# A change to a kernel

A Trainium2 kernel in raw Bass. Each change is traced through the code before it is run; then its result is given, and at the end why.

## The inputs

From the reference program:

~~~python
D_MODEL = 1024
BATCH = 1
SEQ = 1024
DEPTH = 2
DEC_BATCH = 1
DEC_SEQ = 32
PAST_LEN = 512
CHUNK = 64
QBLOCK = 128
N_A = DEPTH // 2
N_B = DEPTH - N_A
H_A = 8
DK_A = D_MODEL // (2 * H_A)
DV_A = D_MODEL // H_A
QK_A = H_A * DK_A
V_A = H_A * DV_A
IN_A = 2 * QK_A + 2 * V_A + 2 * H_A
H_B = 8
HD_B = D_MODEL // (2 * H_B)
K_B = H_B * 2 * HD_B
V_B = H_B * 2 * HD_B
Q_B = H_B * 2 * HD_B
D_FF = 4 * D_MODEL
EPS = 1e-6
NEG_INF = -1e30
kernel_name = 'yoco_mlstm_diffattn_stream_step'
_drawn_inputs = setup_inputs
def setup_inputs(seed: int = 0) -> dict:
    key = jax.random.key(seed)
    ks = jax.random.split(key, 32)
    def nrm(k, shape, scale):
        return jax.random.normal(k, shape, jnp.float32) * scale
    return {
        'x_prompt': nrm(ks[0], (BATCH, SEQ, D_MODEL), 1.0),
        'x_sample': nrm(ks[1], (DEC_BATCH, DEC_SEQ, D_MODEL), 1.0),
        'cache_k': nrm(ks[2], (DEC_BATCH, PAST_LEN, H_B, 2, HD_B), 1.0),
        'cache_v': nrm(ks[3], (DEC_BATCH, PAST_LEN, H_B, 2 * HD_B), 1.0),
        'state_c': nrm(ks[4], (N_A, DEC_BATCH, H_A, DK_A, DV_A), 0.5),
        'state_n': nrm(ks[5], (N_A, DEC_BATCH, H_A, DK_A), 0.5),
        'state_m': nrm(ks[6], (N_A, DEC_BATCH, H_A), 1.0),
        'w_in_a': nrm(ks[7], (N_A, D_MODEL, IN_A), D_MODEL ** -0.5),
        'b_i_a': nrm(ks[8], (N_A, H_A), 0.1),
        'b_f_a': 3.0 + nrm(ks[9], (N_A, H_A), 0.5),
        'g_h_a': 1.0 + nrm(ks[10], (N_A, V_A), 0.02),
        'w_out_a': nrm(ks[11], (N_A, V_A, D_MODEL), V_A ** -0.5),
        'g_kv': 1.0 + nrm(ks[12], (D_MODEL,), 0.02),
        'w_kv': nrm(ks[13], (D_MODEL, K_B + V_B), D_MODEL ** -0.5),
        'w_q_b': nrm(ks[14], (N_B, D_MODEL, Q_B), D_MODEL ** -0.5),
        'lambda_q1': nrm(ks[15], (N_B, HD_B), 0.1),
        'lambda_k1': nrm(ks[16], (N_B, HD_B), 0.1),
        'lambda_q2': nrm(ks[17], (N_B, HD_B), 0.1),
        'lambda_k2': nrm(ks[18], (N_B, HD_B), 0.1),
        'g_sub_b': 1.0 + nrm(ks[19], (N_B, V_B), 0.02),
        'w_o_b': nrm(ks[20], (N_B, V_B, D_MODEL), V_B ** -0.5),
        'g_mix_pre': 1.0 + nrm(ks[21], (DEPTH, D_MODEL), 0.02),
        'g_mix_post': 1.0 + nrm(ks[22], (DEPTH, D_MODEL), 0.02),
        'g_ffn_pre': 1.0 + nrm(ks[23], (DEPTH, D_MODEL), 0.02),
        'g_ffn_post': 1.0 + nrm(ks[24], (DEPTH, D_MODEL), 0.02),
        'w_up': nrm(ks[25], (DEPTH, D_MODEL, D_FF), D_MODEL ** -0.5),
        'w_down': nrm(ks[26], (DEPTH, D_FF, D_MODEL), D_FF ** -0.5),
    }
def setup_inputs(seed=0):
    import zlib
    import numpy as np
    out = dict(_drawn_inputs(seed))
    spreads = {}
    factors = {'g_h_a': 3.607,
     'g_kv': 2.857,
     'lambda_k2': 3.9,
     'g_sub_b': 5.544,
     'g_mix_post': 2.903,
     'g_ffn_pre': 3.21,
     'g_ffn_post': 3.373}
    for name, (base, spread) in spreads.items():
        noise = np.random.default_rng([zlib.crc32(name.encode()), seed]).standard_normal(out[name].shape)
        drawn = base * np.exp(spread * noise) if base else spread * noise
        out[name] = __import__('jax').numpy.asarray(drawn.astype(out[name].dtype))
    for name, factor in factors.items():
        out[name] = (out[name] * factor).astype(out[name].dtype)
    return out
~~~

## The kernel

This version passes the check below. Parts that the changes do not touch are left out, as marked.

~~~python
from contextlib import ExitStack
import math
import concourse.bass as bass
from concourse import mybir
F32 = mybir.dt.float32
F32R = mybir.dt.float32r
ALU = mybir.AluOpType
ACT = mybir.ActivationFunctionType
AX = mybir.AxisListType.X
P = 128
D = 1024
KB = D // P
SEQ, DEC = 1024, 32
T = SEQ + DEC
NG = 3
G = T // NG
PAST = 512
H = 8
DK, DV = 64, 128
LC = 128
NT = SEQ // P
NCH = NT + 1
NPAIR = H // 2
# ... lines 24 to 50 left out
def stream_step(nc, x_prompt, x_sample, cache_k, cache_v, state_c, state_n, state_m, w_in, b_i, b_f, g_h, w_out,
# ... lines 52 to 54 left out
    with ExitStack() as ctx:
        def sb(name, shape, dt=F32, scope=ctx):
            return scope.enter_context(nc.sbuf_tensor(name, shape, dt))
        sems = {}
        def sem(name):
            if name not in sems:
                sems[name] = ctx.enter_context(nc.semaphore(name))
            return sems[name]
        X = sb("X", [P, KB, T])
        XH = sb("XH", [P, KB, T], F32R)
        XL = sb("XL", [P, KB, T], F32R)
        WR = sb("WR", [P, 2, D])
        WH = sb("WH", [P, 2, D], F32R)
        WL = sb("WL", [P, 2, D], F32R)
        RB = sb("RB", [P, T])
        STG = sb("STG", [P, 2, T])
        SQ = sb("SQ", [P, T])
        TV = sb("TV", [P, 3, NCH])
        ident = sb("ident", [P, P])
# ... lines 74 to 80 left out
        with ExitStack() as sc:
            VR = sb("VR", [P, 13, P], F32, sc)
            CK = sb("CK", [P, 4, P], F32, sc)
# ... lines 84 to 86 left out
            QL = sb("QL", [P, 2, T], F32R, sc)
            VH = sb("VH", [P, 13, P], F32R, sc)
# ... lines 89 to 91 left out
            TH = sb("TH", [P, 2, KB, P], F32R, sc)
            TL = sb("TL", [P, 2, KB, P], F32R, sc)
# ... lines 94 to 111 left out
        with ExitStack() as sc:
            WG = sb("WG", [P, KB, 16], F32, sc)
            WGH = sb("WGH", [P, KB, 40], F32R, sc)
            WGL = sb("WGL", [P, KB, 40], F32R, sc)
            RST = sb("RST", [H, T], F32, sc)
            gain_rows = sb("gain_rows", [len(GAINS) * KB, P], F32, sc)
            lam_in = sb("lam_in", [P, 4, DK], F32, sc)
            XT = sb("XT", [P, 4, D], F32, sc)
        with ExitStack() as sc:
            CH = sb("CH", [P, 2, 16, LC], F32, sc)
            RC = sb("RC", [H, 2, LC], F32, sc)
            KN = sb("KN", [P, 4 * P], F32, sc)
            VC = sb("VC", [P, H, DV + 1], F32, sc)
# ... lines 125 to 132 stand in the diff
            mask = sb("mask", [P, LC], F32, sc)
        SN = SQ[:, 0:H * DV].rearrange("p (h e) -> p h e", h=H)
        with ExitStack() as sc:
            OG = sb("OG", [P, 4, T], F32, sc)
        PS = ctx.enter_context(nc.psum_tensor("PS", [P, 8, 512], F32))
# ... lines 138 to 140 left out
        def grp(g):
            return slice(g * G, (g + 1) * G)
# ... lines 143 to 155 left out
        class Chunk:
            def __init__(self, i, m):
                self.n, self.par, self.half = 2 * i + m, m % 2, i + m // 2
                self.sample = isinstance(i, int) and self.n == NT
                self.L = DEC if self.sample else LC
                self.f = slice(0, self.L)
                self.cols = slice(SEQ, T) if self.sample else bass.ds(self.n * LC, LC)
# ... lines 163 to 168 stand in the diff
            def __init__(self, q, m):
                self.hp, self.i = (m % TPT) // (NT + 1), m % (NT + 1)
                self.n = TPT * q + m
                self.h = 2 * q + m // (NT + 1)
                self.par, self.slot = m % 2, m % 6
# ... lines 174 to 179 left out
                self.f = slice(0, self.L)
# ... lines 181 to 187 left out
            def turned(self, T4):
                out = []
                for b in range(0, len(self.blocks), 4):
                    w = min(4, len(self.blocks) - b)
                    if self.sample and b == 4:
                        out.append((PS[0:DEC, 5, 0:self.L], T4[0:DEC, self.par, 4, self.f]))
                    else:
                        out.append((PS[:, 4 + b // 4, 0:w * self.L].rearrange("p (t q) -> p t q", t=w),
                                    T4[:, self.par, b:b + w, self.f]))
                return out
            def number(self, c, w=1):
                return AS[self.f, self.slot, c:c + w]
# ... lines 200 to 210 left out
        def _(sp):
# ... lines 212 to 226 left out
            for j, v in enumerate([lq1, lk1, lq2, lk2]):
                sp.dma_start(lam_in[:, j, :], v.to_broadcast([P, DK])).then_inc(consts, 16)
# ... lines 229 to 264 left out
        def _(pe):
# ... lines 266 to 270 left out
            def unit(s, w_count, g0):
                pe.wait_ge(w_lo, w_count)
                for g in range(NG):
                    bank = PS[:, 3 * s + g, 0:G]
                    pe.wait_ge(bank_free, g0 + (g + 1))
                    for k in range(KB):
                        ws = slice(k * P, k * P + P)
                        mm = three(bank, WH[:, s, ws], WL[:, s, ws], XH[:, k, grp(g)], XL[:, k, grp(g)],
                                   k == 0, k == KB - 1)
                    mm.then_inc(mm_done, 1)
# ... lines 281 to 284 left out
            def first_pair(u0, g0, split, n=2):
                pe.wait_ge(w_lo, u0 + n)
                pe.wait_ge(bank_free, g0 + RING)
                for k in range(KB):
                    pe.wait_ge(sem("x_lo"), KB * SPLITS[split] + k + 1)
                    ws = slice(k * P, k * P + P)
                    for s in range(n):
                        for g in range(NG):
                            mm = three(PS[:, 3 * s + g, 0:G], WH[:, s, ws], WL[:, s, ws], XH[:, k, grp(g)],
                                       XL[:, k, grp(g)], k == 0, k == KB - 1)
                            if k == KB - 1:
                                mm.then_inc(mm_done, 1)
            def token_sums(name):
                pe.wait_ge(sem("sq_sum"), SUMS[name])
                for t in range(NCH):
                    L = P if t < NT else DEC
                    mm = pe.matmul(PS[0:L, 7, t:t + 1], SQ[:, t * P:t * P + L], ones[:, :], start=True, stop=True)
                mm.then_inc(sem("tok_sum"), 1)
            def spread_rms(name):
                n = NORMS[name]
                pe.wait_ge(sem("tok_pow"), n + 1)
                for t in range(NCH):
                    L = P if t < NT else DEC
                    if t == NT:
                        pe.wait_ge(sem("rb"), 3 * n + 1)
                    mm = pe.matmul(PS[:, 6 + t // 4 % 2, (t % 4) * P:(t % 4) * P + L],
                                   TV[0:L, 2, t:t + 1].to_broadcast([L, P]), ident[0:L, 0:L], start=True, stop=True)
                    if t % 4 == 3 or t == NT:
                        mm.then_inc(sem("tok_spread"), 1)
            barrier(pe, PH["load"])
            pe.wait_ge(sem("gains_in"), 16 * 7)
            pe.wait_ge(sem("ident"), 2)
            pe.transpose(PS[:, 7, 0:88], gain_rows[:, :], ident[0:88, 0:88]).then_inc(sem("gains_turned"), 1)
            with pe.Fori(0, NT // 4) as i:
                for j in range(4):
# ... lines 320 to 322 left out
                    for b in range(KB):
                        mm = pe.transpose(PS[:, 2 * (j % 2) + b // 4, (b % 4) * P:(b % 4) * P + P],
                                          XT[:, j, b * P:b * P + P], ident[:, :])
                    mm.then_inc(sem("x_turned"), 1)
# ... lines 327 to 329 left out
            for b in range(KB):
                mm = pe.transpose(PS[:, b // 4, (b % 4) * DEC:(b % 4 + 1) * DEC], XT[0:DEC, 0, b * P:b * P + P], ident[0:DEC, 0:DEC])
            mm.then_inc(sem("x_turned"), 1)
            pe.wait_ge(sem("wg_lo"), 1)
            for g in range(NG):
                pe.wait_ge(sem("x_lo0"), -(-(g + 1) * G // P))
                for k in range(KB):
                    mm = three(PS[0:40, 5 - g, 0:G], WGH[:, k, :], WGL[:, k, :], XH[:, k, grp(g)], XL[:, k, grp(g)],
                               k == 0, k == KB - 1)
                mm.then_inc(sem("gates_mm"), 1)
# ... lines 340 to 342 left out
            unit(1, 2, 3)
            dense(U_PROJ, G_PROJ, 16)
            unit(0, FILL0, 3 * (FILL0 - 1))
# ... lines 346 to 362 stand in the diff
                                   CH[r, C.par, h // 2, C.f], start=True, stop=True)
                mm.then_inc(sem("c_scores"), 1)
            def numerator(C):
                pe.wait_ge(sem("c_vc"), C.n + 1)
                pe.wait_ge(sem("c_vc2"), C.n + 1)
                pe.wait_ge(sem("c_cols"), C.n + 1)
                pe.wait_ge(sem("c_qi"), C.n + 1)
# ... lines 370 to 399 stand in the diff
                for h in range(H):
                    mm = pe.transpose(PS[:, 5 + h // 4, (h % 4) * C.L:(h % 4 + 1) * C.L], HN[C.f, h, :], ident[C.f, C.f])
                mm.then_inc(sem("c_hT"), 1)
            def fill(C, g):
                s = (C.par + 1) % 2
                pe.wait_ge(w_lo, C.n + (FILL0 + 1))
                pe.wait_ge(bank_free, 3 * C.n + (RING + 3 * FILL0 + g))
                for k in range(KB):
                    ws = slice(k * P, k * P + P)
                    mm = three(PS[:, 7, 0:G], WH[:, s, ws], WL[:, s, ws], XH[:, k, grp(g)], XL[:, k, grp(g)],
                               k == 0, k == KB - 1)
                mm.then_inc(mm_done, 1)
# ... lines 412 to 423 left out
            pe.sem_inc(sem("c_hT"), 1)
# ... lines 425 to 432 left out
            pe.wait_ge(sem("cs_in"), 64)
# ... lines 434 to 438 left out
            def boundary(name, u0, g0):
# ... lines 440 to 447 left out
            def mlp(l, u0, g0):
                def group(j, first=False):
                    for m in range(3 if first else 0, 4):
                        unit(m % 2, 8 * j + (u0 + m + 1), 36 * j + (g0 + 3 * m))
                    for d in range(4):
                        s = d % 2
                        pe.wait_ge(w_lo, 8 * j + (u0 + 5 + d))
                        for b in range(2):
                            for g in range(NG):
                                pe.wait_ge(bank_free, 36 * j + (g0 + 12 + 6 * d + 3 * b + g + 1))
                                for k in range(4):
# ... lines 459 to 461 left out
                                    mm = three(PS[:, 3 * b + g, 0:G], WH[:, s, ws], WL[:, s, ws],
                                               HH[:, k, grp(g)], HL[:, k, grp(g)], k == 0, k == 3)
                                mm.then_inc(mm_done, 1)
# ... lines 465 to 470 left out
            def rows_of(s, v3):
                pe.wait_ge(bank_free, RING + G_KV + 3 + v3)
                pe.wait_ge(sem("kv_rows"), v3)
                for t in range(NT):
                    mm = pe.transpose(PS[:, 6 + t // 4, (t % 4) * P:(t % 4) * P + P], STG[:, s, t * P:t * P + P],
                                      ident[:, :])
                    if t % 4 == 3:
                        mm.then_inc(sem("kv_turned"), 1)
                pe.wait_ge(sem("kv_rows"), v3 + 1)
                pe.transpose(PS[0:DEC, 6, 0:P], STG[:, s, SEQ:T], ident[:, :]).then_inc(sem("kv_turned"), 1)
# ... lines 481 to 487 left out
            def att_scores(t, first):
                for m in range(2):
# ... lines 490 to 499 left out
                    if t.sample:
                        if m == 0:
                            pe.wait_ge(sem("kc_lo"), t.h + 1)
                        pe.sem_inc(sem("sample_step"), 1)
                    for c in range(0, t.keys, 512):
# ... lines 505 to 509 left out
                        if not t.sample and c + w == t.keys:
                            pe.matmul(PS[t.f, t.bank(m, c), w - P:w], MA[r, :], MB[r, :], start=False, stop=False,
                                      skip_group_check=True)
                        pe.matmul(out, QH[r, t.hp, qs], kl, start=False, stop=False)
                        mm = pe.matmul(out, QL[r, t.hp, qs], kh, start=False, stop=True)
                    mm.then_inc(sem("a_scores"), 1)
            def att_turn(t):
                pe.wait_ge(sem("a_tlo"), t.n)
                pe.wait_ge(sem("a_comb"), t.n + 1)
                if t.sample:
                    pe.sem_inc(sem("sample_step"), 1)
                for b, K in t.blocks:
                    mm = pe.transpose(PS[0:K, 4 + b // 4, (b % 4) * t.L:(b % 4 + 1) * t.L],
                                      P0[t.f, t.par, b * P:b * P + K], ident[t.f, t.f])
                mm.then_inc(sem("a_turned"), 1)
            def att_values(t, first):
# ... lines 526 to 532 left out
                if t.sample:
                    pe.wait_ge(sem("vc_lo"), t.h + 1)
                    pe.sem_inc(sem("sample_step"), 1)
                for b, K in t.blocks:
                    k = slice(0, K)
                    mm = three(PS[t.f, 6, 0:P], TH[k, t.par, b, t.f], TL[k, t.par, b, t.f], VH[k, t.v0 + b, :],
                               VL[k, t.v0 + b, :], b == 0, b == len(t.blocks) - 1)
                mm.then_inc(sem("a_out"), 1)
            def att_out(t, end):
                pe.wait_ge(sem("a_oc"), t.n + (1 if end else 2))
                pe.wait_ge(sem("a_on"), t.n + 1)
                if t.sample:
                    pe.sem_inc(sem("sample_step"), 1)
                pe.transpose(PS[:, 6, P:P + t.L], ON[t.f, t.par, :], ident[t.f, t.f]).then_inc(sem("a_oT"), 1)
            def att_fill(q, t):
# ... lines 548 to 555 left out
                for k in range((i0 % 24) // 3, (i0 % 24) // 3 + 4):
                    ws = slice(k * P, k * P + P)
                    mm = three(PS[:, 7, 0:G], WH[:, s, ws], WL[:, s, ws], XH[:, k, grp(g)], XL[:, k, grp(g)],
                               k == 0, k == KB - 1)
                if i0 % 24 == 12:
                    mm.then_inc(mm_done, 1)
            def att_cache(q, t):
                pe.wait_ge(sem("ck_in"), 32 * q + (16 * t.hp + 16))
                pe.wait_ge(bank_free, 6 * q + (RING + G_Q + 3 * (t.hp + 1)))
                for b in range(4):
                    mm = pe.transpose(PS[:, 7, b * P:b * P + P], CK[:, b, :], ident[:, :])
                mm.then_inc(sem("a_ckT"), 1)
# ... lines 568 to 596 left out
            for t in range(NCH):
                L = P if t < NT else DEC
# ... lines 599 to 601 left out
                for b in range(KB):
                    mm = pe.transpose(PS[0:L, 2 * (t % 4) + b // 4, (b % 4) * P:(b % 4) * P + P],
                                      X[:, b, t * P:t * P + L], ident[:, :])
                mm.then_inc(sem("y_turned"), 1)
        @block.scalar
        def _(act):
            mm_done, bank_free, w_hi = sem("mm_done"), sem("bank_free"), sem("w_hi")
            def split_hi(s, u2, g):
# ... lines 610 to 612 left out
                act.activation(WH[:, s, :], WR[:, s, :], ACT.Copy).then_inc(w_hi, 1)
            def square(src, s, g):
                act.activation(STG[:, s, grp(g)], src, ACT.Square).then_inc(sem("squared"), 1)
            def take_rms(name):
                n = NORMS[name]
                for b, c in enumerate((slice(0, 512), slice(512, SEQ), slice(SEQ, T))):
                    act.wait_ge(sem("tok_spread"), 3 * n + b + 1)
                    act.activation(RB[:, c], PS[:, 6 + b % 2, 0:c.stop - c.start], ACT.Copy).then_inc(sem("rb"), 1)
            act.sem_inc(sem("x_cp_a"), 2)
            barrier(act, PH["load"])
            act.wait_ge(sem("gains_turned"), 1)
            act.activation(GN[:, :], PS[:, 7, 0:88], ACT.Copy).then_inc(sem("gains"), 1)
            def weights_hi():
# ... lines 626 to 628 left out
                act.activation(WGH[:, :, 0:8], WG[:, :, 0:8], ACT.Copy).then_inc(sem("wg_hi"), 1)
                act.activation(WGH[:, :, 32:40], WG[:, :, 8:16], ACT.Copy).then_inc(sem("wg_hi"), 1)
            def tile(t):
                return (slice(t * P, t * P + P), P) if t < NT else (slice(SEQ, T), DEC)
            def x_tile(t):
# ... lines 634 to 640 left out
                act.activation(X[:, 0:4, c], PS[:, 2 * (t % 2), 0:4 * L].rearrange("p (b t) -> p b t", b=4), ACT.Copy)\
                    .then_inc(sem("x_cp_a"), 1)
            def x_hi(t):
                c, L = tile(t)
                act.wait_ge(sem("x_scaled"), t + 1)
                act.activation(XH[:, :, c], XG[:, t % 2, :, 0:L], ACT.Copy).then_inc(sem("x_hi0"), 1)
# ... lines 647 to 676 left out
            act.dma_start(gate_s.rearrange("r h t -> h r t"), rows[0:H, 0:2, :]).then_inc(sem("gate_st"), 16)
            act.dma_start(m_prompt[0].rearrange("b h -> h b"), rows[0:H, R_M, SEQ - 1:SEQ]).then_inc(sem("m_st"), 16)
            act.dma_start(m_sample[0].rearrange("b h -> h b"), rows[0:H, R_M, T - 1:T]).then_inc(sem("m_st"), 16)
            act.wait_ge(sem("cs_zero"), 1)
# ... lines 681 to 689 stand in the diff
                    stored_unit(i, s, 6 * i + 3 * s, proj_s[2 * i + s])
            def load_qkv(C):
                act.dma_start(CH[:, C.par, :, C.f], proj_s[0:16, :, C.cols].rearrange("b p t -> p b t"))\
                    .then_inc(sem(f"ch_in{C.par}"), 16)
            def load_exponents(C):
                act.dma_start(DT[:, :, C.f], gate_s[0][:, C.cols].unsqueeze(0).to_broadcast([P, H, C.L]))\
                    .then_inc(sem("dt_in"), 16)
            def load_inter(C):
                for a in range(2):
                    act.dma_start(QI[64 * a:64 * a + 64, :, C.f],
                                  gate_s[1].rearrange("(p a) t -> a p t", a=2)[a][:, C.cols].unsqueeze(0)
                                  .to_broadcast([64, NPAIR, C.L])).then_inc(sem("qi_in"), 16)
            def load_rows(C):
                act.dma_start(RC[:, :, C.f], rows[0:H, 2:4, C.cols]).then_inc(sem("rc_in"), 16)
# ... lines 704 to 712 left out
            def chunk_in(C):
                act.wait_ge(sem("c_turned"), C.n + 1)
                act.activation(KN[C.f, :], PS[C.f, 6, :], ACT.Copy, scale=K_SCALE).then_inc(sem("c_kn"), 1)
                act.activation(VC[C.f, 0:4, 0:DV], PS[C.f, 0, :].rearrange("p (h e) -> p h e", h=4), ACT.Copy)\
# ... lines 717 to 719 left out
                for h in range(H):
                    act.activation(DT[C.f, h, C.f], DT[C.f, h, C.f], ACT.Exp, bias=MS[C.f, C.par, 0, h:h + 1])\
                        .then_inc(sem("c_dt"), 1)
# ... lines 723 to 732 stand in the diff
                load_exponents(N)
                if N2 is not None:
                    act.wait_ge(sem("c_scores"), C.n + 1)
# ... lines 736 to 738 left out
                load_inter(N)
                chunk_in(N)
                if N2 is not None:
# ... lines 742 to 748 stand in the diff
                for m in range(2):
                    step(Chunk(i, m), Chunk(i, m + 1), Chunk(i, m + 2), True)
            step(Chunk(NT // 2 - 1, 0), Chunk(NT // 2 - 1, 1), Chunk(NT // 2, 0), True)
            step(Chunk(NT // 2 - 1, 1), Chunk(NT // 2, 0), None, False)
# ... lines 753 to 761 stand in the diff
            act.wait_ge(sem("c_qi"), NT + 1)
            act.wait_ge(sem("c_scores"), NT + 1)
            act.wait_ge(sem("stg0"), 16 * 12)
            act.wait_ge(sem("stg1"), 16 * 12)
# ... lines 766 to 779 stand in the diff
                    if ahead:
                        split_hi(1 - s, i + (u0 // 2 + s), 6 * i + (g0 + 3 * s))
                    for g in range(NG):
# ... lines 783 to 790 left out
            act.wait_ge(sem("st_out"), 128)
            act.wait_ge(sem("m_st"), 32)
            def boundary(name, pre, u0, g0):
                if pre:
                    split_hi(1, u0 // 2, g0)
                take_rms(name + "y")
                if pre:
                    for k in range(KB):
                        act.wait_ge(sem("x_new"), KB * BOUNDS[name] + k + 1)
                        act.activation(XH[:, k, :], X[:, k, :], ACT.Copy, scale=gcol(pre, k)).then_inc(sem("x_hi"), 1)
# ... lines 801 to 804 left out
                    if name in RAW_PAIR:
                        split_hi(0, u0 // 2 + 1, g0 + 3)
                        split_hi(1, u0 // 2 + 1, g0 + 6)
                    take_rms(name + "x")
            def mlp(l, u0, g0):
                def group(j, first=False, last=False):
                    for m in range(4):
                        if not (first and m < 3):
                            split_hi((m + 1) % 2, 4 * j + (u0 // 2 + (m + 1) // 2), 36 * j + (g0 + 3 * m))
# ... lines 814 to 838 left out
            def kv_unit(i, s, h, dp, ds_, keys, behind_split=None):
# ... lines 840 to 846 left out
                for b in range(2):
                    act.wait_ge(sem("kv_turned"), 6 * i + (3 * s + b + 1))
                    act.activation(OT[:, s, 4 * b:4 * b + 4, :], PS[:, 6 + b, :].rearrange("p (t c) -> p t c", t=4),
                                   ACT.Copy).then_inc(sem("kv_rows"), 1)
                act.wait_ge(sem("kv_turned"), 6 * i + (3 * s + 3))
                act.activation(OT[0:DEC, s, NT, :], PS[0:DEC, 6, 0:P], ACT.Copy).then_inc(sem("kv_rows"), 1)
# ... lines 853 to 863 left out
            def queries_in(blocks):
                for k in blocks:
                    act.activation(XH[:, k, :], X[:, k, :], ACT.Copy, scale=gcol("mix_pre1", k)).then_inc(sem("x_hi"), 1)
# ... lines 867 to 884 left out
            def split_k(h1, a_scores):
# ... lines 886 to 888 left out
                act.activation(KH[:, 0:SEQ], KR[:, 0:SEQ], ACT.Copy).then_inc(sem("k_hi"), 1)
            def split_q(h, s, g):
                act.wait_ge(bank_free, 3 * h + (RING + G_Q + g + 1))
                act.activation(QH[:, s, grp(g)], QR[:, grp(g)], ACT.Copy).then_inc(sem("q_hi"), 1)
            def att_extras(q, t, first, last):
                h, more = t.h, not (last and t.hp == 1)
                if t.i == 0:
# ... lines 896 to 898 left out
                    act.activation(KH[:, SEQ:SCOL], PS[:, 7, :], ACT.Copy).then_inc(sem("kc_hi"), 1)
                    split_hi(t.hp, q + (U_Q // 2 + 1), 6 * q + (G_Q + 3 * (t.hp + 1)))
                if t.i == 1:
# ... lines 902 to 904 left out
                    act.activation(VH[:, 0:NT, :], VR[:, 0:NT, :], ACT.Copy).then_inc(sem("v_hi"), 1)
# ... lines 906 to 909 left out
                if t.i == 3:
# ... lines 911 to 915 left out
                    act.activation(VH[0:DEC, NT + 4, :], VR[0:DEC, NT + 4, :], ACT.Copy).then_inc(sem("vc_hi"), 1)
# ... lines 917 to 942 left out
            def att_exp(t, m, first):
# ... lines 944 to 949 left out
                act.activation(dst, t.score(m), ACT.Exp, bias=t.number(m),
                               accum_out=t.number(4 + m)).then_inc(sem("a_exp"), 1)
# ... lines 952 to 993 left out
            act.wait_ge(sem("a_otc"), TPT * NPAIR)
            act.activation(XH[:, KB - 1, :], OTS, ACT.Copy, scale=gcol("sub", KB - 1)).then_inc(sem("x_hi"), 1)
# ... lines 996 to 999 left out
            for t in range(NCH):
                act.wait_ge(sem("y_turned"), t + 1)
                act.activation(y_half(t, 0), PS[0:P if t < NT else DEC, 2 * (t % 4), :], ACT.Copy).then_inc(sem("y_out_a"), 1)
        @block.vector
        def _(dve):
# ... lines 1005 to 1008 left out
            def add_square(s, g, n):
                dve.wait_ge(sem("squared"), n)
                dve.tensor_tensor(SQ[:, grp(g)], SQ[:, grp(g)], STG[:, s, grp(g)], ALU.add).then_inc(sem("sq_sum"), 1)
            def token_rms(name):
# ... lines 1013 to 1017 left out
                else:
                    dve.wait_ge(sem("x_sumsq"), NCH)
                    dve.sem_inc(sem("tok_var"), 1)
                dve.wait_ge(sem("tok_var"), 2 * n + 1)
                dve.tensor_scalar(TV[:, 1, :], TV[:, 0, :], 1.0 / D, EPS, ALU.mult, ALU.add).then_inc(sem("tok_var"), 1)
            def x_lo(k, gain, name):
# ... lines 1024 to 1029 left out
                dve.scalar_tensor_tensor(XL[:, k, :], src, gcol(gain, k), XH[:, k, :].bitcast(F32),
                                         ALU.mult, ALU.subtract).then_inc(sem("x_lo"), 1)
# ... lines 1032 to 1036 left out
            dve.sem_inc(bank_free, RING)
            dve.sem_inc(sem("x_cp_d"), 2)
# ... lines 1039 to 1048 left out
            def x_tile(t):
# ... lines 1050 to 1056 left out
                dve.tensor_tensor(XG[:, t % 2, :, 0:L], X[:, :, c], GN[:, g0:g0 + KB].unsqueeze(2).to_broadcast([P, KB, L]),
                                  ALU.mult).then_inc(sem("x_scaled"), 1)
# ... lines 1059 to 1108 left out
            gl(dve.tensor_scalar(li, li, bg[:, 0:1], None, ALU.add))
            gl(dve.tensor_scalar(lf, lf, bg[:, 1:2], None, ALU.add))
            gl(dve.tensor_scalar(gg, lf, -1.0, None, ALU.mult))
            dve.tensor_tensor(tmp, lf, gg, ALU.max).then_inc(sem("g_abs"), 1)
            dve.wait_ge(sem("g_exp"), 1)
            dve.tensor_scalar(tmp, tmp, 1.0, None, ALU.add).then_inc(sem("g_one"), 1)
# ... lines 1115 to 1118 left out
            gl(dve.tensor_tensor_scan(fc, RST[:, :], lf, 0.0, ALU.mult, ALU.add))
            gl(dve.tensor_tensor_scan(rows[0:H, R_M, 0:SEQ], rows[0:H, R_LF, 0:SEQ], rows[0:H, R_LI, 0:SEQ], 0.0,
                                      ALU.add, ALU.max))
            dve.tensor_tensor_scan(rows[0:H, R_M, SEQ:T], rows[0:H, R_LF, SEQ:T], rows[0:H, R_LI, SEQ:T], bg[:, 2:3],
                                   ALU.add, ALU.max).then_inc(sem("g_m"), 1)
# ... lines 1124 to 1127 left out
            gl(dve.tensor_tensor(gg, li, fc, ALU.subtract))
            gl(dve.tensor_tensor(u_, fc, m_, ALU.subtract))
            dve.tensor_tensor(rows[0:H, R_INTER, 0:SEQ].rearrange("h (c t) -> h c t", c=NT),
                              rows[0:H, R_U, 0:SEQ].rearrange("h (c t) -> h c t", c=NT),
# ... lines 1132 to 1141 stand in the diff
                    proj_unit(i, s, 6 * i + 3 * s, 16 * i)
            proj_unit(8, 0, 48, 16 * 8)
            def masked(C):
                dve.wait_ge(sem("dt_in"), 16 * C.n + 16)
                dve.wait_ge(sem("sel"), 2)
                dve.tensor_tensor(DT[C.f, :, C.f], DT[C.f, :, C.f], mask[C.f, C.f].unsqueeze(1).to_broadcast([C.L, H, C.L]),
                                  ALU.add).then_inc(sem("c_masked"), 1)
            def inter(C):
                dve.wait_ge(sem("qi_in"), 32 * C.n + 32)
                dve.wait_ge(sem(f"ch_in{C.par}"), 16 * C.half + 16)
                dve.tensor_copy(DEC4[:, :], QI[:, :, C.L - 1]).then_inc(sem("c_dec"), 1)
                dve.wait_ge(sem("c_dec"), C.n + 1)
# ... lines 1154 to 1160 stand in the diff
            def weighted(C):
                dve.wait_ge(sem("c_scores"), C.n + 1)
                dve.wait_ge(sem("c_dt"), 8 * C.n + 8)
                for a in range(2):
                    dve.scalar_tensor_tensor(SD[C.f, a:H:2, C.f], PS[C.f, 3 + a, 0:4 * C.L].rearrange("p (h t) -> p h t", h=4),
                                             K_SCALE, DT[C.f, a:H:2, C.f], ALU.mult, ALU.mult).then_inc(sem("c_sd"), 1)
                dve.wait_ge(sem("c_kn"), C.n + 1)
                k3 = KN[C.f, :].rearrange("p (h d) -> p h d", h=H)
                dve.tensor_tensor(k3, k3, DT[C.f, :, C.L - 1:C.L].to_broadcast([C.L, H, DK]), ALU.mult)\
                    .then_inc(sem("c_kw"), 1)
            def cl(C, k, ins):
# ... lines 1172 to 1196 stand in the diff
                cl(C, 5, dve.tensor_tensor(C.number(5), C.number(3), C.number(3), ALU.mult))
                cl(C, 6, dve.tensor_tensor(C.number(5), C.number(5), C.number(4), ALU.mult))
                cl(C, 7, dve.tensor_scalar(C.number(5), C.number(5), 1.0 / DV, EPS, ALU.mult, ALU.add))
            def normed(C):
                dve.wait_ge(sem("c_pow"), C.n + 1)
                cl(C, 8, dve.tensor_tensor(C.number(7), C.number(6), C.number(3), ALU.mult))
                dve.tensor_tensor(HN[C.f, :, :], HN[C.f, :, :], C.number(7).unsqueeze(2).to_broadcast([C.L, H, DV]),
                                  ALU.mult).then_inc(sem("c_hs"), 1)
            def output(C):
                dve.wait_ge(sem("c_hT"), C.n + 2)
                dve.tensor_copy(Y[:, :, C.cols].rearrange("p (b h) t -> p b h t", b=2),
                                PS[:, 5:7, 0:4 * C.L].rearrange("p b (h t) -> p b h t", h=4)).then_inc(sem("c_y"), 1)
            def take_o(C, g):
                s = (C.par + 1) % 2
                if g == 0:
                    dve.wait_ge(sem(f"stg{s}"), 16 * C.half + 16 * (8 + C.par))
                dve.wait_ge(mm_done, 3 * C.n + (3 * FILL0 + g + 1))
                dve.tensor_tensor(STG[:, s, grp(g)], PS[:, 7, 0:G], RB[:, grp(g)], ALU.mult).then_inc(bank_free, 1)
            def step(C, N, filled):
# ... lines 1216 to 1228 left out
                if filled:
                    take_o(C, 2)
                    split_lo((C.par + 1) % 2, C.n + (FILL0 + 3))
# ... lines 1232 to 1247 left out
            for k in range(KB):
                if k == 0:
                    dve.wait_ge(sem("c_y"), NCH + 2)
# ... lines 1251 to 1273 left out
            def boundary(name, post, pre, u0=None, g0=None):
# ... lines 1275 to 1278 left out
                for k in range(KB):
                    if k < POOL_Y:
                        dve.tensor_tensor(Y[:, k, :], Y[:, k, :], RB[:, :], ALU.mult).then_inc(sem("y_scaled_d"), 1)
# ... lines 1282 to 1299 left out
            def mlp(l, u0, g0):
                def group(j, first=False, last=False):
# ... lines 1302 to 1308 left out
                    for m in range(4):
                        if not (first and m < 3):
                            split_lo((m + 1) % 2, 8 * j + (u0 + m + 2))
                        for g in range(NG):
# ... lines 1313 to 1320 left out
                            dve.scalar_tensor_tensor(MT[:, n % 2, :], PS[:, 3 * (m % 2) + g, 0:G], 0.0, RB[:, grp(g)],
                                                     ALU.max, ALU.mult).then_inc(bank_free, 1)
# ... lines 1323 to 1328 left out
                    for d in range(4):
                        if not (last and l == 1 and d == 3):
                            split_lo((d + 1) % 2, 8 * j + (u0 + d + 6))
                        for b in range(2):
                            for g in range(NG):
# ... lines 1334 to 1336 left out
                                dve.tensor_tensor(y, y, PS[:, 3 * b + g, 0:G], ALU.add).then_inc(bank_free, 1)
# ... lines 1338 to 1467 left out
            pool.memset(ident[:, :], 0.0).then_inc(sem("ident"), 1)
            pool.wait_ge(sem("ident"), 1)
            pool.affine_select(out=ident[:, :], in_=ident[:, :], compare_op=ALU.not_equal, fill=1.0, base=0,
                               pattern=[[-1, P]], channel_multiplier=1).then_inc(sem("ident"), 1)
# ... lines 1472 to 1578 left out
~~~

## The check

Each version is built for the chip and then run in the instruction-level simulator with its race detector on. The run must end, and the outputs must be finite and agree with the reference within bounds. A version can fail by a data race, a semaphore race, a deadlock, NaN or inf, wrong values, a read of memory that it has not written, or a refusal by the build. The simulator fills memory that was never written with NaN and refuses most reads of bytes that still belong to an earlier tile.

## Change 1, to the kernel above

~~~diff
--- before.py
+++ after.py
@@ -125,8 +125,8 @@
             DT = sb("DT", [P, H, LC], F32, sc)
             SD = sb("SD", [P, H, LC], F32, sc)
             QI = sb("QI", [P, NPAIR, LC], F32, sc)
-            CB = sb("CB", [P, NPAIR, 2, DV + 1], F32, sc)
-            CS = sb("CS", [P, NPAIR, 2, DV + 1], F32, sc)
+            CB = sb("CB", [P, NPAIR, DV + 1], F32, sc)
+            CS = sb("CS", [P, NPAIR, DV + 1], F32, sc)
             HN = sb("HN", [P, H, DV], F32, sc)
             MS = sb("MS", [P, 2, 8, H], F32, sc)
             DEC4 = sb("DEC4", [P, NPAIR], F32, sc)
@@ -163,6 +163,9 @@
                 self.state = CS if self.sample else CB
             def number(self, c):
                 return MS[self.f, self.par, c, :]
+            def summed(self, h, w=DV + 1):
+                o = (h // 2 if h < 6 else h % 2) * (DV + 1)
+                return PS[self.f, h % 2 if h < 6 else 2, o:o + w]
         FILL0 = U_PROJ + 17
         TPT = 2 * (NT + 1)
         class Tile:
@@ -346,17 +349,17 @@
             def turn_in(C):
                 pe.wait_ge(sem(f"ch_in{C.par}"), 16 * C.half + 16)
                 pe.wait_ge(sem("rc_in"), 16 * C.n + 16)
-                pe.wait_ge(sem("c_hn"), 2 * C.n + 2)
-                pe.wait_ge(sem("c_qn"), C.n + 1)
+                pe.wait_ge(sem("c_hn"), 3 * C.n + 3)
+                pe.wait_ge(sem("c_qn"), 3 * C.n + 3)
                 pe.wait_ge(sem("c_y"), C.n + 1)
                 for b in range(4):
                     pe.transpose(PS[C.f, 6, b * P:b * P + P], CH[:, C.par, 4 + b, C.f], ident[:, :])
                 for b in range(H):
                     pe.transpose(PS[C.f, b // 4, (b % 4) * P:(b % 4) * P + P], CH[:, C.par, 8 + b, C.f], ident[:, :])
-                pe.transpose(PS[C.f, 2, 0:H], RC[:, 0, C.f], ident[0:H, 0:H])
-                pe.transpose(PS[C.f, 2, H:2 * H], RC[:, 1, C.f], ident[0:H, 0:H]).then_inc(sem("c_turned"), 1)
+                pe.transpose(PS[C.f, 2, 496:496 + H], RC[:, 0, C.f], ident[0:H, 0:H])
+                pe.transpose(PS[C.f, 2, 496 + H:512], RC[:, 1, C.f], ident[0:H, 0:H]).then_inc(sem("c_turned"), 1)
             def scores(C):
-                pe.wait_ge(sem("c_upd"), 5 * C.n + 5)
+                pe.wait_ge(sem("c_upd"), 4 * C.n + 4)
                 for h in range(H):
                     r = slice(64 * (h % 2), 64 * (h % 2) + 64)
                     mm = pe.matmul(PS[C.f, 3 + h % 2, (h // 2) * C.L:(h // 2 + 1) * C.L], CH[r, C.par, 4 + h // 2, C.f],
@@ -370,30 +373,30 @@
                 pe.wait_ge(sem("c_sd"), 2 * C.n + 2)
                 S = C.state
                 for p in range(NPAIR):
-                    b, o = p // 2, 256 * (p % 2)
-                    pe.matmul(PS[C.f, b, o:o + 256], QI[:, p, C.f], S[:, p, :, 0:DV], start=True, stop=False,
-                              skip_group_check=True)
-                    pe.matmul(PS[C.f, 2, 2 * p:2 * p + 2], QI[:, p, C.f], S[:, p, :, DV], start=True, stop=False,
-                              skip_group_check=True)
                     for a in range(2):
-                        h = 2 * p + a
-                        pe.matmul(PS[C.f, b, o + a * P:o + a * P + P], SD[C.f, h, C.f], VC[C.f, h, 0:DV],
+                        r = slice(64 * a, 64 * a + 64)
+                        pe.matmul(C.summed(2 * p + a), QI[r, p, C.f], S[r, p, :], start=True, stop=False,
+                                  skip_group_check=True)
+                        if p == NPAIR - 1:
+                            mm = pe.matmul(C.summed(2 * p + a), SD[C.f, 2 * p + a, C.f], VC[C.f, 2 * p + a, :],
+                                           start=False, stop=True, skip_group_check=True)
+                    for a in range(2 if p < NPAIR - 1 else 0):
+                        pe.matmul(C.summed(2 * p + a), SD[C.f, 2 * p + a, C.f], VC[C.f, 2 * p + a, :],
                                   start=False, stop=True, skip_group_check=True)
-                        mm = pe.matmul(PS[C.f, 2, h:h + 1], SD[C.f, h, C.f], VC[C.f, h, DV:DV + 1],
-                                       start=False, stop=True, skip_group_check=True)
                 mm.then_inc(sem("c_num"), 1)
             def contribution(C):
                 pe.wait_ge(sem("c_y"), C.n + 2)
                 pe.wait_ge(sem("c_kw"), C.n + 1)
                 for p in range(NPAIR):
-                    k = KN[C.f, p * P:p * P + P]
-                    pe.matmul(PS[:, 3 + p // 2, 256 * (p % 2):256 * (p % 2) + 256], k, VC[C.f, 2 * p:2 * p + 2, 0:DV],
-                              start=True, stop=True)
-                    mm = pe.matmul(PS[:, 5, p:p + 1], k, VC[C.f, 2 * p, DV:DV + 1], start=True, stop=True)
+                    for a in range(2):
+                        h = 2 * p + a
+                        mm = pe.matmul(PS[64 * a:64 * a + 64, 3 + p // 3, (p % 3) * (DV + 1):(p % 3 + 1) * (DV + 1)],
+                                       KN[C.f, h * DK:(h + 1) * DK], VC[C.f, h, :], start=True, stop=True,
+                                       skip_group_check=True)
                 mm.then_inc(sem("c_kv"), 1)
             def turn_out(C, last=False):
                 if last:
-                    pe.wait_ge(sem("c_upd"), 5 * C.n + 10)
+                    pe.wait_ge(sem("c_upd"), 4 * C.n + 8)
                 else:
                     pe.wait_ge(sem("c_kn"), C.n + 2)
                 pe.wait_ge(sem("c_hs"), C.n + 1)
@@ -681,9 +684,9 @@
             sc_, sn_ = state_c[0, 0], state_n[0, 0]
             for a in range(2):
                 r = slice(64 * a, 64 * a + 64)
-                act.dma_start(CS[r, :, a, 0:DV], sc_.rearrange("(q a) d e -> a d q e", a=2)[a]).then_inc(sem("cs_in"), 16)
+                act.dma_start(CS[r, :, 0:DV], sc_.rearrange("(q a) d e -> a d q e", a=2)[a]).then_inc(sem("cs_in"), 16)
                 with nc.allow_non_contiguous_dma(reason="one normaliser column"):
-                    act.dma_start(CS[r, :, a, DV:DV + 1], sn_.rearrange("(q a) (d o) -> a d q o", a=2, o=1)[a])\
+                    act.dma_start(CS[r, :, DV:DV + 1], sn_.rearrange("(q a) (d o) -> a d q o", a=2, o=1)[a])\
                         .then_inc(sem("cs_in"), 16)
             with act.Fori(1, 8) as i:
                 for s in range(2):
@@ -723,10 +726,16 @@
             def chunk_out(C):
                 act.wait_ge(sem("c_num"), C.n + 1)
                 act.wait_ge(sem("c_hT"), C.n + 1)
-                for b in range(2):
-                    act.activation(HN[C.f, 4 * b:4 * b + 4, :], PS[C.f, b, :].rearrange("p (h e) -> p h e", h=4), ACT.Copy)\
-                        .then_inc(sem("c_hn"), 1)
-                act.wait_ge(sem("c_hn"), 2 * C.n + 4)
+                for a in range(2):
+                    act.activation(HN[C.f, a:6:2, :], PS[C.f, a, 0:3 * (DV + 1)].rearrange("p (h e) -> p h e", h=3)[:, :, 0:DV],
+                                   ACT.Copy).then_inc(sem("c_hn"), 1)
+                act.activation(HN[C.f, 6:8, :], PS[C.f, 2, 0:2 * (DV + 1)].rearrange("p (h e) -> p h e", h=2)[:, :, 0:DV],
+                               ACT.Copy).then_inc(sem("c_hn"), 1)
+                for a in range(2):
+                    act.activation(C.number(2)[:, a:6:2], PS[C.f, a, DV:3 * (DV + 1):DV + 1], ACT.Copy)\
+                        .then_inc(sem("c_qn"), 1)
+                act.activation(C.number(2)[:, 6:8], PS[C.f, 2, DV:2 * (DV + 1):DV + 1], ACT.Copy).then_inc(sem("c_qn"), 1)
+                act.wait_ge(sem("c_hn"), 3 * C.n + 6)
                 act.activation(SN[C.f, :, :], HN[C.f, :, :], ACT.Square).then_inc(sem("c_sn"), 1)
             def step(C, N, N2, filled):
                 act.wait_ge(sem("c_kw"), C.n + 1)
@@ -742,7 +751,8 @@
                     load_rows(N2)
                 if filled:
                     stored_unit(C.half + (8 + C.par), (C.par + 1) % 2, 3 * C.n + 3 * FILL0, proj_s[C.n + 17], True)
-            act.sem_inc(sem("c_hn"), 2)
+            act.sem_inc(sem("c_hn"), 3)
+            act.sem_inc(sem("c_qn"), 3)
             chunk_in(Chunk(0, 0))
             load_rows(Chunk(0, 1))
             with act.Fori(0, NT // 2 - 1) as i:
@@ -753,9 +763,9 @@
             def state_out(S, c_o, n_o):
                 for a in range(2):
                     r = slice(64 * a, 64 * a + 64)
-                    act.dma_start(c_o.rearrange("(q a) d e -> a d q e", a=2)[a], S[r, :, a, 0:DV]).then_inc(sem("st_out"), 16)
+                    act.dma_start(c_o.rearrange("(q a) d e -> a d q e", a=2)[a], S[r, :, 0:DV]).then_inc(sem("st_out"), 16)
                     with nc.allow_non_contiguous_dma(reason="one normaliser column"):
-                        act.dma_start(n_o.rearrange("(q a) (d o) -> a d q o", a=2, o=1)[a], S[r, :, a, DV:DV + 1])\
+                        act.dma_start(n_o.rearrange("(q a) (d o) -> a d q o", a=2, o=1)[a], S[r, :, DV:DV + 1])\
                             .then_inc(sem("st_out"), 16)
             def load_o(k):
                 act.dma_start(OG[:, k % 4, :], proj_s[16 + k]).then_inc(sem(f"og_in{k % 4}"), 16)
@@ -766,14 +776,14 @@
             for k in range(4):
                 load_o(k)
             chunk_out(Chunk(NT // 2, 0))
-            act.wait_ge(sem("c_upd"), 5 * NT + 5)
+            act.wait_ge(sem("c_upd"), 4 * NT + 4)
             state_out(CB, c_prompt[0, 0], n_prompt[0, 0])
             for k in range(KB):
                 act.wait_ge(sem("h_gated"), k + 1)
                 act.activation(XH[:, k, :], Y[:, k, :], ACT.Copy).then_inc(sem("x_hi"), 1)
                 if k < 4:
                     load_o(k + 4)
-            act.wait_ge(sem("c_upd"), 5 * NT + 10)
+            act.wait_ge(sem("c_upd"), 4 * NT + 8)
             state_out(CS, c_sample[0, 0], n_sample[0, 0])
             def dense_hi(g0, u0):
                 def one(i, s, ahead=True):
@@ -1132,10 +1142,9 @@
                               MP[:, 0:NT].unsqueeze(2).to_broadcast([H, NT, LC]), ALU.add)
             dve.tensor_scalar(rows[0:H, R_INTER, SEQ:T], rows[0:H, R_U, SEQ:T], MP[:, NT:NCH], None, ALU.add)\
                 .then_inc(sem("g_inter"), 1)
-            dve.memset(CS[:, :, :, :], 0.0).then_inc(sem("cs_zero"), 1)
-            dve.memset(CB[:, :, :, :], 0.0).then_inc(sem("c_upd"), 5)
+            dve.memset(CS[:, :, :], 0.0).then_inc(sem("cs_zero"), 1)
+            dve.memset(CB[:, :, :], 0.0).then_inc(sem("c_upd"), 4)
             dve.memset(VC[:, :, DV:DV + 1], 1.0)
-            dve.sem_inc(sem("c_qn"), 1)
             dve.sem_inc(sem("c_y"), 2)
             with dve.Fori(1, 8) as i:
                 for s in range(2):
@@ -1154,7 +1163,7 @@
                 dve.tensor_tensor(QI[:, :, C.f], CH[:, C.par, 0:4, C.f], QI[:, :, C.f], ALU.mult).then_inc(sem("c_qi"), 1)
             def chunk_in(C):
                 dve.wait_ge(sem("c_turned"), C.n + 1)
-                dve.tensor_copy(MS[C.f, C.par, 0:2, :], PS[C.f, 2, 0:2 * H].rearrange("p (r h) -> p r h", r=2))\
+                dve.tensor_copy(MS[C.f, C.par, 0:2, :], PS[C.f, 2, 496:512].rearrange("p (r h) -> p r h", r=2))\
                     .then_inc(sem("c_cols"), 1)
                 dve.tensor_copy(VC[C.f, 4:8, 0:DV], PS[C.f, 1, :].rearrange("p (h e) -> p h e", h=4))\
                     .then_inc(sem("c_vc2"), 1)
@@ -1172,25 +1181,17 @@
                 ins.then_inc(sem("c_den"), 1)
                 dve.wait_ge(sem("c_den"), 8 * C.n + k)
             def denominator(C):
-                dve.wait_ge(sem("c_num"), C.n + 1)
-                dve.tensor_copy(C.number(2), PS[C.f, 2, 0:H]).then_inc(sem("c_qn"), 1)
-                dve.wait_ge(sem("c_qn"), C.n + 2)
+                dve.wait_ge(sem("c_qn"), 3 * C.n + 6)
                 cl(C, 1, dve.scalar_tensor_tensor(C.number(4), C.number(2), -1.0, C.number(2), ALU.mult, ALU.max))
                 cl(C, 2, dve.tensor_tensor(C.number(4), C.number(4), C.number(1), ALU.max))
                 cl(C, 3, dve.reciprocal(C.number(3), C.number(4)))
             def update(C):
-                S, u0 = C.state, 5 * C.n + 5
-                s3 = S[:, :, :, :].rearrange("p q a b -> p q (a b)")
-                dve.tensor_tensor(s3, s3, DEC4[:, :].unsqueeze(2).to_broadcast([P, NPAIR, 2 * (DV + 1)]), ALU.mult)\
-                    .then_inc(sem("c_upd"), 1)
+                S = C.state
                 dve.wait_ge(sem("c_kv"), C.n + 1)
-                dve.wait_ge(sem("c_upd"), u0 + 1)
-                for a in range(2):
-                    r = slice(64 * a, 64 * a + 64)
-                    out = S[r, :, a, 0:DV].rearrange("p (b q) e -> p b q e", b=2)
-                    new = PS[r, 3:5, :].rearrange("p b (q x e) -> p b q x e", q=2, x=2)[:, :, :, a, :]
-                    dve.tensor_tensor(out, out, new, ALU.add).then_inc(sem("c_upd"), 1)
-                    dve.tensor_tensor(S[r, :, a, DV], S[r, :, a, DV], PS[r, 5, 0:NPAIR], ALU.add).then_inc(sem("c_upd"), 1)
+                for p in range(NPAIR):
+                    new = PS[:, 3 + p // 3, (p % 3) * (DV + 1):(p % 3 + 1) * (DV + 1)]
+                    dve.scalar_tensor_tensor(S[:, p, :], S[:, p, :], DEC4[:, p:p + 1], new, ALU.mult, ALU.add)\
+                        .then_inc(sem("c_upd"), 1)
             def variance(C):
                 dve.wait_ge(sem("c_sn"), C.n + 1)
                 cl(C, 4, dve.reduce_sum(C.number(4), SN[C.f, :, :], AX))
~~~

### Trace

1. The hunks, in order.
- `CB`, `CS` shrink to `[P, NPAIR, DV + 1]`.
- New `summed(h)`: bank `h % 2` for h < 6, else bank 2, 129 columns each.
- `turn_in`: waits `c_hn`, `c_qn` at 3n+3; the RC transposes move to bank 2, 496:512. `scores` waits `c_upd` 4n+4.
- `numerator`: K=64 `QI[r]` matmuls plus `SD` matmuls into `summed`. `contribution`: M=64 outputs in banks 3, 4. `turn_out(last)` waits 4n+8.
- State loads drop the `a` axis.
- `chunk_out`: three `c_hn` copies and three new `c_qn` copies on ScalarE.
- Seeds `c_hn` 3, `c_qn` 3. State stores drop the `a` axis; `c_upd` waits become 4NT+4, 4NT+8.
- Memsets reshaped, `c_upd` seed 4, the VectorE `c_qn` seed removed.
- VectorE `chunk_in` reads bank 2, 496:512. `denominator` loses its PSUM copy. `update` becomes four `scalar_tensor_tensor`.

2. Layout. Heads 0, 2, 4 lie in bank 0 at 0, 129, 258 (end 387); heads 1, 3, 5 likewise in bank 1. Heads 6, 7 lie in bank 2 at 0 and 129 (end 258), clear of 496:512. `HN[C.f, a:6:2]` is three heads against `h=3`; `DV:3*(DV+1):DV+1` gives columns 128, 257, 386; bank 2 gives 128, 257. Contribution: p = 0, 1, 2 in bank 3 at 0, 129, 258 and p = 3 in bank 4 at 0; `update` uses the same expression. Head 2p+a lands on partitions 64a onward, matching `S[r, p, :]` and the DMA view `(q a)`. `KN[C.f, h*DK:(h+1)*DK]` reaches 512, the width of `KN`. Indices agree.

3. Written-bits in `numerator`. The Trainium skill, PSUM — Partial Sum Buffer, states that a start matmul clears the bits of its whole bank on the quadrants written, so two groups open in one bank and quadrant cannot both start. For p = 0: start h0 (bank 0), start h1 (bank 1), add h0, add h1. For p = 1, h2 starts in bank 0 after h0 is closed; only bits are cleared, the data stays. For p = 3, `if p == NPAIR - 1` gives start h6, add h6, start h7, add h7, so h6 is finished before h7 clears bank 2. In `contribution` every matmul has `start=True, stop=True`. The sums are right.

4. Counts. `c_hn` and `c_qn` start at 3 and gain 3 per chunk: after chunk n both stand at 3n+6. `turn_in` for n = 0, 4, 8 needs 3, 15, 27, reached after chunk n−1. `denominator` needs 6, 18, 30, and the Square waits the same on `c_hn`. `c_upd` starts at 4 and stands at 4n+8 after `update(n)`: `scores` needs 4, 20, 36; `state_out(CB)` needs 36 (after chunk 7); `state_out(CS)` and the last `turn_out` need 40. Every value is reached at the end of a whole group.

5. Banks 0 to 2 across engines. `numerator` now writes bank 2 and waits `c_cols` n+1, which follows the VectorE read of 496:512; `c_vc`, `c_vc2` cover banks 0 and 1. `chunk_out(n)` reads after `c_num` n+1. The next `turn_in` waits 3(n+1)+3 = 3n+6 on both semaphores, so all six ScalarE reads are complete before the overwrite. VectorE reads bank 2 only after `c_turned`, which lies behind those waits, so ScalarE and VectorE never share the bank.

6. New writer of `MS[.., par, 2, :]`. ScalarE now writes row 2. Can this overtake the VectorE reads in `denominator(n−2)`, same parity? `chunk_out(n)` waits `c_hT` n+1; with the seed `pe.sem_inc(sem("c_hT"), 1)` that is `turn_out(n−1)`, which waited `c_hs` n from `normed(n−1)`. That follows `cl` self-waits on `c_den` that cover the reads of chunk n−2. The three writes cover columns 0 to 7 without overlap, before the wait at 3n+6.

7. Waits removed. `denominator` loses `c_num` n+1, but `c_qn` 3n+6 comes from ScalarE after that same wait. `update` loses `dve.wait_ge(sem("c_upd"), u0 + 1)`, which ordered the scale before the add; the two are now one instruction on disjoint p. Is `update(n)` ordered after `update(n−1)` on `CB`? It waits `c_kv` n+1; `contribution(n)` follows `scores(n)` on TensorE, and `scores(n)` waited `c_upd` 4n+4. The same wait frees banks 3 and 4 and orders `numerator(n)` reading `S`. The write of `S` against the reads of `numerator(n)`: the old scale had no wait at all in `update`, the new one waits `c_kv`; the VectorE `step` lines that call `denominator` and `update` are left out. `DEC4` is written in `inter`, followed by `dve.wait_ge(sem("c_dec"), C.n + 1)`.

8. Operand legality. The `scalar_tensor_tensor` has one PSUM input, and `S` and `DEC4` both start at partition 0. `QI[r]` and `S[r]` share start partition 0 or 64. The contribution outputs start at 0 or 64. All PSUM offsets are whole fp32 elements and each output stays inside one bank. All of `S` is written by the memsets, and `VC[..., DV]` by its memset.

9. Row tiles in one bank. The Trainium skill, PSUM — Partial Sum Buffer, also states that two TensorE writes from different row tiles of one tiling mode into one bank and quadrant collide. For p < 3 the K=64 tiles at rows 0 and 64 go to banks 0 and 1, apart. For p = 3 both write bank 2: rows 0:64, then an `SD` matmul, then rows 64:128, with no semaphore between. The Trainium skill, TensorE: Matmul & The Clock Gate, says matmuls start and end in program order and overlap when their row groups differ. In prompt chunks the `SD` matmul spans all 128 rows, so it shares rows with both neighbours and separates them. In the sample chunk `C.f` is 0:32: `SD` for h6 occupies rows 0:32, and the next matmul occupies rows 64:128, both on bank 2, partitions 0:32. The next `SD` for h7 on rows 0:32 accumulates onto the columns just written from rows 64:128. Odd heads in bank 1 show the same pairing with one matmul in between. These tiles differ in size (32 against 64 rows), and the Trainium skill does not say whether that pairing collides or whether the detector treats it as a conflict. This stays open as a possible bank conflict in the last chunk.

10. Weighing. No count, index, written-bit or first-read fault was found, and no deadlock follows from the printed waits. The one open risk is step 9, possible only, met at chunk 8 at the latest trip. The riskiest certain hazard, two starts in bank 2, is closed by `if p == NPAIR - 1`, and the cross-engine use of bank 2 by `pe.wait_ge(sem("c_qn"), 3 * C.n + 3)` with the `c_cols` wait. The forecast is a pass, with a data race on bank 2 as the likeliest alternative.

Verdict before the run: it passes the check (chance of passing: 62 in 100).

### Result

The version failed with a data race.

~~~text
PsumBankConflict: PSUM bank conflict (core 0): PE WRITE(PS) and the earlier PE WRITE(PS) both use PSUM bank 2, partitions 0-31, and nothing orders them: the earlier instruction is PE instruction #1413 and engine PE is only synchronized with PE instructions through #1400. PSUM collision: two Tensor Engine matmuls from different row tiles (stationary operands at SBUF partitions 0 and 64, tiling mode 64x128) write the same PSUM bank quadrant (partitions 0-127 and 0-127) without ordering. The PE array runs different row tiles of one tiling mode concurrently; on trn2 this is NRT error 1004 (PSUM_COLLISION) at 4 or more fp32 columns per matmul and silently wrong sums at 1-2 columns.
Prior Instruction I-1063 :  PE Matmult out=[dt.float32@PS_set+1024:[[4096, 128], [1, 129]]] in=[dt.float32@CB_set+387:[[516, 64], [1, 129]], dt.float32@QI_set+384:[[512, 64], [1, 128]]] start_tensor_calc=True stop_tensor_calc=False tile_size=(64, 128) tile_position=(0, 0) 
Current Instruction I-1065 :  PE Matmult out=[dt.float32@PS_set+1153:[[4096, 128], [1, 129]]] in=[dt.float32@CB_set+33411:[[516, 64], [1, 129]], dt.float32@QI_set+33152:[[512, 64], [1, 128]]] start_tensor_calc=True stop_tensor_calc=False tile_size=(64, 128) tile_position=(64, 0) 
  F
~~~

## Trying a fix

Step 9 named the pair but held the `SD` matmul between to be a separator in prompt chunks. The message, cut after "F", refutes that. I-1063 writes `PS`+1024, bank 2 column 0, from `CB`+387 (3 × 129) at tile position (0, 0): head 6. I-1065 writes `PS`+1153, 129 columns on, from `CB`+33411 (64 × 516 + 387) at (64, 0): head 7. The output has 128 partitions, so this is a prompt chunk. The change's K=64 `QI[r]` matmul and `summed`, which puts heads 6 and 7 in bank 2, set it off. A repair needs completion of head 6 before head 7 starts. Bank 0 cannot take a fourth head, 387 + 129 = 516 being over 512; bank 1 neither. For p < 3 the two row halves use separate banks, and `contribution` starts every operand at one row.

~~~diff
--- before.py
+++ after.py
@@ -381,4 +381,7 @@
                             mm = pe.matmul(C.summed(2 * p + a), SD[C.f, 2 * p + a, C.f], VC[C.f, 2 * p + a, :],
                                            start=False, stop=True, skip_group_check=True)
+                            if a == 0:
+                                mm.then_inc(sem("c_h6"), 1)
+                                pe.wait_ge(sem("c_h6"), C.n + 1)
                     for a in range(2 if p < NPAIR - 1 else 0):
                         pe.matmul(C.summed(2 * p + a), SD[C.f, 2 * p + a, C.f], VC[C.f, 2 * p + a, :],
~~~

The `SD` matmul of head 6 raises `c_h6` once per chunk, and TensorE waits for n+1 before head 7, so both K=64 writes to bank 2 are ordered. The next increment follows that wait in program order, so the count is safe. Only one semaphore is added. The remaining risk is the sample chunk, where 32-row `SD` matmuls meet 64-row ones at row 64 in banks 1 and 2; their tiling modes differ, so a conflict is unlikely but not excluded. Chance of passing: 80 in 100.

The patched version passed the check.

The pass confirms that ordering head 7 behind head 6 in bank 2 removes the reported conflict; the patched version was not run on a chip. The patch cures that fault: matmuls complete in program order, so when the head-6 `SD` matmul has completed, the head-6 `QI[r]` matmul before it has too. That `numerator` runs once per chunk and in chunk order, on which the count of `c_h6` depends, rests on TensorE lines that are left out. "A repair needs completion of head 6 before head 7 starts" is too strong: a separate bank, with its own guards, would also keep them apart.

## Why change 1 failed

The deciding rule stands in the message and in the Trainium skill, PSUM — Partial Sum Buffer: different row tiles of one tiling mode must not write one bank and quadrant unsynchronised. Before the change, `QI[:, p, C.f]` was a full-height operand starting at partition 0, so `numerator` had no row tile at 64. `scores` uses both row tiles, but `3 + h % 2` gives each its own bank.

An unordered pair of row tiles of one tiling mode on one bank and quadrant is a real collision on trn2 (status 1004 at 4 or more fp32 columns per matmul). Whether an interposed 128-row matmul keeps the pair apart on a chip was not run.

The trace in hindsight. Step 9 found the pair and dismissed it: "In prompt chunks the `SD` matmul spans all 128 rows, so it shares rows with both neighbours and separates them." The separation was assumed. Program order of starts and ends does not establish it. Step 9 also missed a pair in the sample chunk: the two `QI[r]` matmuls of heads 6 and 7 are 64-row tiles of one tiling mode there too, with only a 32-row `SD` matmul between them, so the sizes it compared were not those of the whole sequence. The patch orders that pair as well.

Step 10 is therefore wrong about when the risk is met, "at chunk 8", and in its forecast of a pass, though the alternative it named, a data race on bank 2, is what came. What it says of `if p == NPAIR - 1` holds, but only for the written-bits; that line does not order the two row tiles. The counts of step 4 hold.

The sample-chunk pairing (rows 0:32 against 64:128) remains in the patched version. In bank 1 one matmul on bank 0 lies between; in bank 2 the head-6 `SD` matmul is now waited for, but the head-7 `SD` matmul directly follows the one on rows 64:128. The simulator accepted both; the chip case is not run.

To carry over. When a change splits a matmul into 64-row tiles or repacks PSUM outputs, list for each bank the start partitions of the stationary operands that write it. Two row tiles of one tiling mode on one bank and quadrant need separate banks, separate quadrants, or a wait or an explicit drain between them; a full-height matmul issued between them did not satisfy the checker here.
